# A change to a kernel

A Trainium2 kernel in raw Bass. Each change is traced through the code before it is run; then its result is given, and at the end why.

## The inputs

From the reference program:

~~~python
D_MODEL = 1024
BATCH = 1
SEQ = 512
DEPTH = 2
MEM_LEN = 256
Q_BLOCK = 128
MAX_GROUPS = 8
N_BRANCHES = 4
BRANCH_WIDTH = 256
MLA_HEADS = 4
MLA_NOPE = 64
MLA_ROPE = 32
MLA_V = 64
MLA_Q_RANK = 384
MLA_KV_RANK = 256
ROPE_THETA = 10000.0
SB_HEADS = 4
SB_HEAD_DIM = 64
FOX_HEADS = 4
FOX_HEAD_DIM = 64
MEM_HEADS = 4
MEM_HEAD_DIM = 64
MERGE_RANK = 128
RMS_EPS = 1e-6
LN_EPS = 1e-5
DEEPNORM_ALPHA = (2 * DEPTH) ** 0.25
DEEPNORM_BETA = (8 * DEPTH) ** -0.25
IN_SPLITS = (
    MLA_Q_RANK,
    MLA_KV_RANK,
    MLA_ROPE,
    3 * SB_HEADS * SB_HEAD_DIM,
    3 * FOX_HEADS * FOX_HEAD_DIM,
    FOX_HEADS,
    MEM_HEADS * MEM_HEAD_DIM,
    N_BRANCHES * BRANCH_WIDTH,
    MERGE_RANK,
)
IN_WIDTH = sum(IN_SPLITS)
HEAD_DIM = 64
GRID_W = 64
NQ_A = 4
NKV_A = 2
NQ_B = 4
NKV_B = 2
NH_C = 4
NQ_D = 4
NKV_D = 2
DIFF_DIM = HEAD_DIM // 2
BRANCH_W = 4 * HEAD_DIM
D_MIX = 4 * BRANCH_W
WINDOW = 128
NA_KH = 8
NA_KW = 16
EPS = 1e-6
NEG_INF = -1e30
_drawn_inputs = setup_inputs
def setup_inputs(seed=0):
    out = dict(first_inputs(seed))
    for name, value in second_inputs(seed + 1).items():
        if name != "x":
            out[name + "_2"] = value
    return out
def setup_inputs(seed=0):
    import zlib
    import numpy as np
    out = dict(_drawn_inputs(seed))
    spreads = {}
    factors = {'mem': 5.462,
     'mla_q_norm': 8.0,
     'mla_w_qb': 4.766,
     'mla_kv_norm': 8.0,
     'mla_w_kvb': 3.329,
     'fox_forget_bias': 3.524,
     'w_mem_kv': 5.187,
     'norm_g_2': 4.154,
     'qn_a_2': 8.0,
     'kn_a_2': 8.0,
     'sink_b_2': 8.0,
     'rpb_c_2': 8.0,
     'lam_q2_2': 4.734,
     'lam_k2_2': 8.0,
     'subln_d_2': 8.0,
     'final_g_2': 2.779}
    for name, (base, spread) in spreads.items():
        noise = np.random.default_rng([zlib.crc32(name.encode()), seed]).standard_normal(out[name].shape)
        drawn = base * np.exp(spread * noise) if base else spread * noise
        out[name] = __import__('jax').numpy.asarray(drawn.astype(out[name].dtype))
    for name, factor in factors.items():
        out[name] = (out[name] * factor).astype(out[name].dtype)
    return out
~~~

## The kernel

This version passes the check below. Parts that the changes do not touch are left out, as marked.

~~~python
import itertools
from contextlib import ExitStack
import numpy as np
import concourse.bass as bass
import concourse.mybir as mybir
F32 = mybir.dt.float32
F32R = mybir.dt.float32r
I32 = mybir.dt.int32
ALU = mybir.AluOpType
ACT = mybir.ActivationFunctionType
AXX = mybir.AxisListType.X
P = 128
S = 512
D = 1024
NEG = -1e30
ALPHA = 4 ** 0.25
TWO_PI = 2 * np.pi
MERGE_FIRST = (0, 1, 3)
# ... lines 19 to 25 stand in the diff
    at = 0
    def put(name, a):
        nonlocal at
        a = np.asarray(a, np.float32)
        if a.shape[0] < P:
            a = np.concatenate([a, np.zeros((P - a.shape[0], a.shape[1]), np.float32)])
        CONST_COLS[name] = (at, at + a.shape[1])
        at += a.shape[1]
        parts.append(a)
    p = np.arange(P)[:, None]
    c = np.arange(P)[None, :]
    put("ident", p == c)
    invf = (np.float64(10000.0) ** (-np.arange(0, 32, 2) / 32)).astype(np.float32)
# ... lines 39 to 63 left out
    put("after", np.concatenate([np.zeros((P, 384)), c >= p], 1))
    k = np.arange(3 * P)[None, :] - P
    put("window", np.where(np.abs(k - p) <= 128, 0.0, NEG))
# ... lines 67 to 70 left out
def rope_tables():
    t = np.arange(S)
    out = []
    def table(pos_of, d):
        inv = (np.float64(10000.0) ** (-np.arange(0, d, 2) / d)).astype(np.float32)
        rows_c, rows_s = [], []
        for r in range(P):
            ang = (pos_of(r).astype(np.float32) * inv[r % d % (d // 2)]).astype(np.float32).astype(np.float64)
            rows_c.append(np.cos(ang))
            rows_s.append(np.sin(ang))
        out.append(np.array(rows_c, np.float32))
        out.append(np.array(rows_s, np.float32))
# ... lines 83 to 88 left out
class Signal:
# ... lines 90 to 98 left out
    def at(self, key):
        return self.values.get(key, 0)
# ... lines 101 to 111 left out
class Waits:
    def __init__(self, e):
        self.e, self.seen = e, {}
    def wait_ge(self, signal, value):
        if self.seen.get(signal, 0) < value:
            self.seen[signal] = value
            self.e.wait_ge(signal.sem, value)
class Use:
    def __init__(self, slot, before):
        self.slot, self.before, self.ended = slot, before, {}
    def free(self):
        return self.before.ended.items() if self.before else ()
class Slot:
    def __init__(self, i):
        self.i, self.busy, self.latest, self.since = i, False, None, 0
    def take(self):
        assert not self.busy
        self.busy, self.latest = True, Use(self, self.latest)
        return self.latest
class Ring:
    def __init__(self, slots):
        self.slots = slots
    def take(self):
        return min((s for s in self.slots if not s.busy), key=lambda s: s.since).take()
GIVEN = itertools.count(1)
def give(*uses):
    for u in uses:
        u.slot.busy, u.slot.since = False, next(GIVEN)
# ... lines 140 to 145 left out
BEFORE = {"sb": "mem", "fox": "mla", "D": "A", "C": "B"}
PAIRED = ("A", "B", "D")
def keys_of(br, i):
    if br == "mem":
        return 0, 2
    if br in ("mla", "sb", "fox"):
        return 0, i + 1
    if br == "B":
        return max(0, i - 1), min(4, i + 2)
    return 0, 4
def head_at(br, c, half):
    return c + 2 * half if br in PAIRED else 2 * c + half
def output_spans(br, ih):
    out = []
    for j in range(keys_of(br, 3)[1]):
        ii = [i for i in (2 * ih, 2 * ih + 1) if keys_of(br, i)[0] <= j < keys_of(br, i)[1]]
        if ii:
            out.append((j, 128 * ii[0], 128 * ii[-1] + 128))
    return out
def cost_of(s):
# ... lines 166 to 183 stand in the diff
    out = []
    for l in range(2):
        memory = [(f"mkv{n}", 8, 256, l, 256 * n) for n in range(2)]
        out += (memory if l else []) + [("mq", 8, 256, l, 2212), ("g3", 8, 256, l, 3236)] + ([] if l else memory)
        out += [("cq0", 8, 256, l, 0), ("cq1", 8, 256, l, 256), ("ckr", 8, 256, l, 512), ("g0", 8, 256, l, 2468),
                ("qb", 3, 384, l, 0), ("kvb", 2, 512, l, 0)]
        out += [(n, 8, 256, l, c) for n, c in (("g1", 2724), ("sbq", 672), ("sbk", 928), ("sbv", 1184), ("g2", 2980),
                                               ("fq", 1440), ("fk", 1696), ("fv", 1952))]
        out.append(("mr", 8, 128, l, 3492))
        out += [("mga", 9, 128, l, 128 * m) for m in range(8)]
        out += [("mgb", 3, 512, l, 512 * m) for m in range(2)]
        out += [("wo", 8, 256, l, 256 * m) for m in range(4)]
    for l in range(2):
        for br, o in (("A", 0), ("B", 768), ("D", 2560), ("C", 1536)):
            names = ["q", "k", "v", "g"] if br == "C" else ["q", "kv", "g"]
            for i in [len(names) - 1] + list(range(len(names) - 1)):
                out.append((br + names[i], 8, 256, l, o + 256 * i))
        out += [("wo2a", 6, 256, l, 256 * m) for m in range(4)]
        out.append(("wo2b", 2, D, l, 0))
    return out
WEIGHTS = weights_in_order()
LOGS, TANHS, GATES = "natural_log_exp_and_others", "exp_and_others", "sigmoid_and_others"
FUNCTIONS = {"gate": (TANHS, GATES), "sqk": (GATES,), "qk": (LOGS, TANHS), "dqk": (LOGS, TANHS), "mtanh": (TANHS, GATES)}
FUNCTIONS.update((k, (LOGS,)) for k in ("rroot", "qnormed", "dsquares", "norm_x", "rms1", "foxgate", "lambdas"))
def plan(known):
    steps, measured, table = [], {}, [None]
    def put(kind, **at):
        sets = FUNCTIONS.get(kind)
        if sets and table[0] not in sets:
            table[0] = sets[0]
            steps.append(Step("set", name=sets[0]))
        if kind == "table" and at["n"] == 12:
            table[0] = LOGS
        steps.append(Step(kind, **at))
        return steps[-1]
    banks = [Slot(i) for i in range(8)]
    ALL, G, OB = Ring(banks), Ring(banks[0:3]), Ring(banks[7:8])
    GR, AT = [ALL], Ring(banks[3:7])
    TM, TA = Ring([Slot(i) for i in range(3)]), Ring([Slot(i) for i in range(3, 6)])
    TN, U = Ring([Slot(0)]), Ring([Slot(0), Slot(1)])
# ... lines 224 to 257 left out
    def pieces(ks, end, stop, **at):
        for k in range(len(ks)):
            over = k + 1 >= len(ks)
            put("mm", ks=ks[k:k + 1], k0=ks[0], first=at["start"] and k == 0, last=end and over, stop=stop and over,
                done=False, **at)
            if k + 1 < len(ks):
# ... lines 264 to 266 left out
    def gemm(mode, j, c0, c1, act, ks, n=S, tile=0, b=None, off=0, start=True, end=True, stop=True):
        if b is None:
            b = GR[0].take()
        yield from pieces(ks, end, stop, start=start, mode=mode, j=j, c0=c0, c1=c1, act=act, n=n, tile=tile, b=b, off=off)
        return b
    def advance_late(late):
        return [g for g in late if next(g, g) is not g]
    def opened(w, ep, between):
        held = [GR[0].take() for _ in range(2)]
        for half in range(2):
            for c in range(2):
                drain(gemm("fm", w, 128 * c, 128 * c + 128, ("x", ep), range(8), n=256, b=held[c], off=256 * half,
# ... lines 279 to 281 left out
        return held
# ... lines 283 to 288 left out
    def run(g):
        last = None
        for x in g:
            if x is not None:
                last = x
        return last
    def features(ep, i, src=()):
        for half in range(2):
            b = GR[0].take()
# ... lines 298 to 300 left out
    def gate(name, ep, br, l, between=None):
        w = wnext(name)
        held, u = opened(w, ep, between) if between else [], None
        for c in range(2):
            b = held[c] if held else (yield from gemm("fm", w, 128 * c, 128 * c + 128, ("x", ep), range(8)))
            u = u or U.take()
            put("gate", l=l, br=br, u=u, c=c, b=b)
            give(b)
            yield
        wdone(w)
        yield u
    def now():
        while clock[0] < len(steps):
            clock[1] += cost_of(steps[clock[0]])
            clock[0] += 1
# ... lines 316 to 376 stand in the diff
    def nothing():
        pass
    def recip(br, c, es, sm, rt):
        rt[c] = TA.take()
        put("recip", br=br, e=es, sm=sm, rt=rt[c])
        give(sm)
    def softmax_front(l, br, c, i, sm, rt):
# ... lines 384 to 390 stand in the diff
        give(*b)
        def mix():
            put("dmix", l=l, i=i, e=es, sm=sm, ta=ta)
# ... lines 394 to 400 stand in the diff
        give(*b)
# ... lines 402 to 408 stand in the diff
            put("out", l=l, br=br, c=c, b=ob, ta=ta, u=u, yc=yc)
            give(ta)
        return [u], f
    def step(g):
        x = next(g, g)
        return None if x is g else x or 0
    def rest_of(g):
        while step(g) is not None:
            pass
    def alongside(tag, main, fill, tail=iter(())):
        GR[0], AT.slots = (Ring(banks[0:2]), banks[2:7]) if tag[0] == "D" else (G, banks[3:7])
        total_m, total_f = known.get(tag, (20000, 60000))
        f, ready = 0, 0
        def fills():
            nonlocal f
            t = now()
            more = step(fill) is not None
# ... lines 426 to 432 stand in the diff
        while f < LEAD:
# ... lines 434 to 440 stand in the diff
            elif not fills():
                break
        def counted():
            n, r = m, ready
            while r is not None:
                yield r
                t = now()
                r = step(main)
                n += now() - t
            measured[tag] = n, f
        return counted()
    def finish_main(tail):
        rest_of(tail)
        GR[0] = ALL
    def chain(*gens):
        for g in gens:
            yield from g
# ... lines 458 to 461 left out
    def finish(chains):
        gens = [chain(*c) for c in chains]
        while gens:
            for g in list(gens):
                if next(g, g) is g:
                    gens.remove(g)
            tick()
    def proj_fm(name, l, br, part, ep, wide):
        w = wnext(name)
        for c in range(2):
            b = yield from gemm("fm", w, 128 * c, 128 * c + 128, ("x", ep), range(8))
# ... lines 473 to 476 left out
    def proj_tok(name, l, br, ep):
        w = wnext(name)
        for i in range(4):
            b = yield from gemm("tok", w, 0, 256, ("x", ep), range(8), tile=i)
# ... lines 481 to 501 left out
    def mla_proj(l, box):
        sq = []
        def take_tile(w, c0):
            b = yield from gemm("fm", w, c0, c0 + 128, ("x", l), range(8))
            tm = TM.take()
            put("raw", l=l, n=len(sq), b=b, tm=tm)
            give(b)
            sq.append(tm)
            yield
        def normed(grp, dim, gain):
            b = GR[0].take()
            for n in grp:
                put("squares", l=l, n=n, b=b, tm=sq[n], first=n == grp[0], last=n == grp[-1])
                give(sq[n])
            tm = TM.take()
            put("rroot", l=l, b=b, tm=tm, dim=dim)
            yield
            tn = TN.take()
            put("normed", l=l, b=b, tm=tm, tn=tn, dim=dim, grp=grp, gain=gain)
            give(b, tm, tn)
        w = wnext("cq0")
        yield from take_tile(w, 0)
        yield from take_tile(w, 128)
        wdone(w)
        w = wnext("cq1")
        yield from take_tile(w, 0)
        b = yield from gemm("fm", w, 128, 256, ("x", l), range(8))
# ... lines 529 to 533 left out
        sq.append(TM.take())
# ... lines 535 to 537 left out
        yield from take_tile(w, 0)
        next(norm_q, None)
        b = yield from gemm("fm", w, 128, 256, ("x", l), range(8))
# ... lines 541 to 546 left out
        g0 = gate("g0", l, "mla", l)
        for x in g0:
            if x is not None:
# ... lines 550 to 553 left out
        for c in range(2):
            b = yield from gemm("fm", w, 128 * c, 128 * c + 128, ("nq", l), range(3))
# ... lines 556 to 559 left out
        def turn_rope(part, src):
            b, t2 = GR[0].take(), TM.take()
            put("rope1", l=l, part=part, src=src, b=b, tm=t2)
            give(b, t2)
        b = yield from gemm("fm", w, 256, 384, ("nq", l), range(3))
        tm = TM.take()
# ... lines 566 to 571 left out
        for c in range(2):
            b = yield from gemm("fm", w, 128 * c, 128 * c + 128, ("nkv", l), range(2))
# ... lines 574 to 579 left out
        for i in range(4):
            b = yield from gemm("kvv", w, 256, 512, ("nkv", l), range(2), tile=i)
# ... lines 582 to 586 left out
        e_ = TM.take()
        put("foxgate", l=l, e=e_)
        give(e_)
    def gate_into(box, name, br, l):
        for x in gate(name, l, br, l):
            if x is not None:
                box["u"] = x
            yield
    def fox_proj(l, box):
        yield from gate_into(box, "g2", "fox", l)
        put("zeros", l=l)
        h = 0
        for part in ("q", "k"):
            n = 0
            for _ in proj_fm("f" + part, l, "fox", part, l, True):
# ... lines 602 to 607 left out
        yield from proj_tok("fv", l, "fox", l)
    def merge_term(l, m, n, w, k0, c0, first):
        b = yield from gemm("up", w, c0, c0 + 128, ("mr", l), (k0 + 2,))
        tm = TM.take()
# ... lines 612 to 614 left out
        b = yield from gemm("br", w, c0, c0 + 128, ("y", l, n), (k0, k0 + 1))
# ... lines 616 to 647 left out
    for l in range(2):
        w = wnext("mq")
        if l:
            held = [drain(gemm("fm", w, 128 * c, 128 * c + 128, ("x", l), range(8))) for c in range(2)]
        else:
            held = opened(w, l, lambda: last_features(l, *X))
# ... lines 654 to 660 left out
        if l == 0:
# ... lines 662 to 664 left out
            for _ in aside.pop():
# ... lines 666 to 668 left out
        tail = alongside(f"mem{l}", attention(l, "mem", softmax_front, out_gated(u, 6)), mla_proj(l, box))
        u_before, u, box = u, box["u"], {}
        def then(tail, *uses):
            yield from tail
            give(*uses)
        def sb_proj():
            yield from gate_into(box, "g1", "sb", l)
            yield from proj_fm("sbq", l, "sb", "q", l, False)
            yield from proj_fm("sbk", l, "sb", "k", l, True)
            yield from proj_tok("sbv", l, "sb", l)
        tail = then(tail, u_before)
        tail = alongside(f"mla{l}", attention(l, "mla", softmax_front, out_gated(u, 0)), sb_proj(), tail)
        u_before, u, box = u, box["u"], {}
        tail = alongside(f"sb{l}", attention(l, "sb", stick_front, out_gated(u, 2)), fox_proj(l, box), then(tail, u_before))
        u_before, u = u, box["u"]
        tail = then(tail, u_before)
        tail = alongside(f"fox{l}", attention(l, "fox", softmax_front, out_gated(u, 4)), merge_most(l), tail)
        finish_main(tail)
        give(u)
        X, X0 = [TT.take() for _ in range(4)], [ER.take() for _ in range(4)]
# ... lines 689 to 713 left out
        held = [drain(gemm("tok", w, 0, 256, ("m", l), range(6), tile=i, end=False, stop=False)) for i in range(4)]
        for i in range(4):
            out_tile(0, i, drain(gemm("tok", w, 0, 256, ("m", l), (6, 7), tile=i, b=held[i], start=False)))
# ... lines 717 to 723 left out
        pair = [wnext("wo") for _ in range(2)]
        st["hold"], late = True, []
        for i in range(4):
            for m in (2, 3):
                b = drain(gemm("tok", pair[m - 2], 0, 256, ("m", l), range(8), tile=i))
                advance_late(late)
# ... lines 730 to 737 left out
            late.append(settle(i))
        st["hold"] = False
        if l:
            for i in range(2):
                advance_late(late)
                run(features(2, i))
            while advance_late(late):
                pass
            give(*X, *X0)
        else:
            parts = mem_parts(1)
            for turned in ((0, 1), (2,), (3,), ()):
                next(parts)
                advance_late(late)
# ... lines 752 to 755 left out
    def project(l, br, box):
        ep = 2 + l
        for x in gate(br + "g", ep, br, l, (lambda: last_features(ep)) if br == "A" else None):
            if x is not None:
                box["u"] = x
            yield
        if br == "C":
            w = "Cq"
            yield from proj_fm("Cq", l, br, "q", ep, False)
            yield from proj_fm("Ck", l, br, "k", ep, True)
            yield from proj_tok("Cv", l, br, ep)
# ... lines 767 to 770 left out
        def beside(g):
            while True:
# ... lines 773 to 776 left out
                for x in list(sides):
                    if next(x, x) is x:
                        sides.remove(x)
                yield
        def behind(n, tm, sq):
            for _ in range(3):
                yield
            b, t2 = GR[0].take(), TM.take()
            put("rope2", l=l, br=br, n=n, src=tm, b=b, tm=t2)
            give(b, t2)
            if br == "A":
                b = GR[0].take()
                put("qsquares", l=l, n=n, b=b, sq=sq)
                yield
                tn = TN.take()
                put("qnormed", l=l, n=n, b=b, sq=sq, tn=tn, src=tm)
                give(b, tn, sq)
            give(tm)
            yield
        for n in range(3):
# ... lines 797 to 800 left out
            b = yield from beside(gemm("fm", w, c0, c0 + 128, ("x", ep), range(8)))
            tm = TM.take()
            sq = TM.take() if br == "A" else None
            put("pair", l=l, br=br, n=n, b=b, tm=tm, sq=sq)
            give(b)
            sides.append(behind(n, tm, sq))
            yield
        b = yield from beside(gemm("fm", w, 128, 256, ("x", ep), range(8)))
        for x in sides:
            for _ in x:
                pass
        wdone(w)
        tm = TM.take()
        put("vcopy", l=l, br=br, b=b, tm=tm)
        give(b)
        b = GR[0].take()
# ... lines 817 to 819 left out
    def out_partial(l, before):
        for m in range(4):
            w = wnext("wo2a")
            held = {}
            if m == 0:
                for i in range(2):
                    held[i] = yield from gemm("tok", w, 0, 256, ("y2", l), range(4), tile=i, end=False, stop=False)
                rest_of(before)
            for i in range(4):
                b = yield from gemm("tok", w, 0, 256, ("y2", l), range(4 if i in held else 0, 6), tile=i, b=held.get(i),
                                    start=i not in held)
                put("acc", l=l, m=m, i=i, b=b)
                give(b)
                yield
            wdone(w)
    for l in range(2):
# ... lines 836 to 859 stand in the diff
        for n, br in enumerate("ABDC"):
            u = box["u"]
            box = {}
            fill = project(l, "ABDC"[n + 1], box) if br != "C" else out_partial(l, tail)
            if br == "B":
# ... lines 865 to 871 stand in the diff
            def then(tail, u=u, br=br):
                yield from tail
                give(u)
                if br == "D":
                    put("growload", l=l)
            tail = then(tail)
        finish_main(tail)
        first["w"] = wnext("wo2b")
        X0, X = [ER.take() for _ in range(4)], [TT.take() for _ in range(4)]
        late = []
        def settle(i):
            if l == 0:
                put("xstore2", l=l, i=i, x=X[i])
# ... lines 885 to 890 left out
        for i in range(4):
            for m in range(2):
                b = part(i, m, 0)
                part(i, m, 1, b)
                put("sum", l=l, i=i, m=m, b=b, x=X[i])
                give(b)
            late.append(settle(i))
            advance_late(late)
            tick()
        wdone(first["w"])
        if l == 0:
            run(features(3, 0))
            while advance_late(late):
                pass
            run(features(3, 1))
        else:
            while advance_late(late):
# ... lines 908 to 921 left out
def build(nc, ctx, a, out):
    def sb(name, shape, dt=F32):
        return ctx.enter_context(nc.sbuf_tensor(name, shape, dt))
    cst = sb("cst", [P, CONSTS.shape[1]])
    xh, xl = sb("xh", [P, 8, S], F32R), sb("xl", [P, 8, S], F32R)
    yh, yl = sb("yh", [P, 8, S], F32R), sb("yl", [P, 8, S], F32R)
    wr = sb("wr", [P, 2, 2048])
    wh, wl = sb("wh", [P, 2, 2048], F32R), sb("wl", [P, 2, 2048], F32R)
    setA = sb("setA", [P, 5120])
    setB = sb("setB", [P, 4096])
    u = sb("u", [P, 2, 2, S])
    prob = sb("prob", [P, 3, 2048])
    tmp = sb("tmp", [P, 6, S])
    scr = sb("scr", [P, 2 * S])
    tbias = sb("tbias", [P, 2, 896])
    tabs = sb("tabs", [P, 2, S])
    par = sb("par", [P, 32])
    small = sb("small", [P, 3, 32])
    fz = sb("fz", [36, S])
    mrh, mrl = sb("mrh", [P, S], F32R), sb("mrl", [P, S], F32R)
    lam, sub, qna8, nsink = sb("lam", [P, 2]), sb("sub", [P, 2]), sb("qna8", [P, 2]), sb("nsink", [P, 2, 4])
    ls = sb("ls", [P, 4])
    stats = sb("stats", [P, 4, 36])
    banks = [ctx.enter_context(nc.psum_tensor(f"pb{i}", [P, S], F32)) for i in range(8)]
    def C(name, p0=0, p1=P):
        lo, hi = CONST_COLS[name]
        return cst[p0:p1, lo:hi]
    def mask_cols(name, lo, hi):
        b = CONST_COLS[name][0]
        return cst[:, b + lo:b + hi]
# ... lines 952 to 959 left out
    def sm(use, c, n=1):
        return small[:, use.slot.i, c:c + n]
    def gated(use):
        return u[:, use.slot.i, :, :]
# ... lines 964 to 976 left out
    xacc = setA[:, 0:4 * D].rearrange("p (t c) -> p t c", t=4)
    lnp = setA[:, 0:2 * D].rearrange("p (g c) -> p g c", g=2)
# ... lines 979 to 991 left out
    QKV = {"mem": (narrow(setB, 3072)[0], mk, mv), "mla": (*narrow(setA, 4096)[0:2], wide_a[2]), "sb": narrow(setB, 3072),
           "fox": wide_a, "A": paired(setA), "B": paired(setB), "C": narrow(setB, 2048), "D": paired(setA)}
    biases = [setB[:, 3072:3968], setA[:, 4096:4992], tbias[:, 0, :], tbias[:, 1, :]]
    ROT = {"A": ("rot16", 0), "B": ("rot32", 2), "D": ("rot16", 4)}
    SCALE = {"mla": float(96 ** -0.5)}
# ... lines 997 to 1005 left out
    def scratch(name):
        return nc.dram_tensor(name, (S, D), F32, kind="Internal").ap().rearrange("(t p) c -> p t c", p=P)
# ... lines 1008 to 1025 left out
    def weights(j, lo=False):
        _, kc, n = WEIGHTS[j][0:3]
        return (wl if lo else wh)[:, j % 2, 0:kc * n].rearrange("p (k c) -> p k c", k=kc)
# ... lines 1029 to 1062 left out
    def tensor_program(e):
# ... lines 1064 to 1069 left out
        def act_ready(act, k, upto):
# ... lines 1071 to 1081 left out
            elif what == "y":
                w.wait_ge(y_lo, y_lo.at(("out", act[1], "fox" if act[2] == 2 else "sb", 1)))
            elif what == "m":
                w.wait_ge(a_lo, a_lo.at(("merged", act[1], k)))
            elif what == "y2":
                w.wait_ge(y_lo, y_lo.at(("out", act[1], "B", 1)))
                if k >= 4:
                    w.wait_ge(a_lo, a_lo.at(("dsplit", act[1], k - 4)))
            elif what == "yc":
                w.wait_ge(y_lo, y_lo.at(("out", act[1], "C", act[2])))
        def heads_ready(l, br):
# ... lines 1093 to 1096 left out
            elif br == "mla":
                w.wait_ge(v_fn, v_fn.at(("rope1", l, "q")))
# ... lines 1099 to 1108 left out
        for s in STEPS:
# ... lines 1110 to 1138 left out
                act_ready(act, s["ks"][0], tile if mode == "tok" else (s["off"] + n) // 128 - 1)
# ... lines 1140 to 1172 left out
            elif k in ("qk", "sqk"):
                l, br, c, i = s["l"], s["br"], s["c"], s["i"]
                lo, hi = keys_of(br, i)
# ... lines 1176 to 1179 left out
                q_, k_, _ = QKV[br]
# ... lines 1181 to 1198 left out
            elif k == "dqk":
# ... lines 1200 to 1204 left out
                q_, k_, _ = QKV["D"]
# ... lines 1206 to 1210 left out
            elif k == "turn":
                br, i, b, p = s["br"], s["i"], s["b"], s["e"]
                lo, hi = keys_of(br, i)
# ... lines 1214 to 1217 left out
                elif br == "sb":
                    w.wait_ge(v_att, v_att.at(("sticks", p)))
# ... lines 1220 to 1225 left out
            elif k == "rturn":
# ... lines 1227 to 1229 left out
                w.wait_ge(v_att, v_att.at(("recip", s["rt"])))
# ... lines 1231 to 1233 left out
                t.then_inc(aux.sem, aux.mark(b, ends=(s["rt"],)))
            elif k == "pv":
                l, br, c, ih, b = s["l"], s["br"], s["c"], s["ih"], s["b"]
# ... lines 1237 to 1248 left out
                t.then_inc(heado.sem, heado.mark(b, *([("heado", l, br, c)] if ih else []), ends=s["t"]))
# ... lines 1250 to 1295 left out
    def scalar_program(e):
# ... lines 1297 to 1299 left out
        for s in STEPS:
# ... lines 1301 to 1341 left out
            elif k == "head" and s["part"] == "k":
# ... lines 1343 to 1351 left out
                else:
                    if br == "sb":
                        w.wait_ge(y_lo, y_lo.at(("normed", l, 4)))
                        w.wait_ge(v_fn, v_fn.at(("rope1", l, "q")))
# ... lines 1356 to 1362 left out
            elif k == "gate":
# ... lines 1364 to 1367 left out
                act(gated(s["u"])[:, c, :], bank(b), ACT.Tanh, 0.5).then_inc(a_fn.sem, a_fn.mark(("gate", s["u"], c)))
# ... lines 1369 to 1422 left out
            elif k == "xload":
# ... lines 1424 to 1427 left out
                w.wait_ge(heado, heado.at(("heado", l, "fox", 1)))
# ... lines 1429 to 1436 left out
                if l:
                    e.dma_start(grow, bcast(a["norm_g_2"], 0, D)).then_inc(d_res.sem, d_res.mark())
                e.dma_start(lnp[:, 0, :], bcast(a["ln_gain"], l, D)).then_inc(d_res.sem, d_res.mark())
                e.dma_start(lnp[:, 1, :], bcast(a["ln_bias"], l, D)).then_inc(d_res.sem, d_res.mark(("ln", l)))
# ... lines 1441 to 1452 left out
            elif k == "rms1":
# ... lines 1454 to 1459 left out
                else:
                    w.wait_ge(v_fn, v_fn.at(("sum", ep - 3, i, 1)))
# ... lines 1462 to 1465 left out
                act(st[:, 32:33], st[:, 30:31], ACT.Ln, 1.0 / D, C("eps6")).then_inc(a_fn.sem, a_fn.mark())
                w.wait_ge(a_fn, a_fn.n)
                act(st[:, 32:33], st[:, 32:33], ACT.Exp, -0.5).then_inc(a_fn.sem, a_fn.mark(("rmsroot", ep, i)))
            elif k == "qk":
                l, br, c, i = s["l"], s["br"], s["c"], s["i"]
                lo, hi = keys_of(br, i)
# ... lines 1472 to 1482 left out
                if br == "B" and i == 3:
                    for half in range(2):
                        t = act(sm(s["sm"], 24 + 4 * half, 4), sm(s["sm"], 4 * half, 4), ACT.Exp, 1.0,
                                pcol(f"sink{l}", head_at("B", c, half)))
                        t.then_inc(a_att.sem, a_att.mark(("sink", s["sm"])))
# ... lines 1488 to 1512 left out
            elif k == "turn" and s["half"]:
                lo, hi = keys_of(s["br"], s["i"])
# ... lines 1515 to 1521 left out
            elif k == "out":
                l, br, c = s["l"], s["br"], s["c"]
                w.wait_ge(v_fn, v_fn.at(("gated", s["ta"])))
# ... lines 1525 to 1549 left out
            elif k == "accload":
                l = s["l"]
                w.wait_ge(heado, heado.at(("heado", l, "D", 1)))
# ... lines 1553 to 1555 left out
            elif k == "growload":
                l = s["l"]
                w.wait_ge(v_fn, v_fn.at(("dgated", l, 1)))
                w.wait_ge(a_lo, a_lo.at(("dsplit", l, 1)))
                src = bcast(a["norm_g_2"], 1, D) if l == 0 else bcast(a["final_g_2"].unsqueeze(0), 0, D)
                e.dma_start(grow, src).then_inc(d_res.sem, d_res.mark(("grow", l)))
            elif k == "dgate":
                w.wait_ge(v_fn, v_fn.at(("dout", s["l"], s["c"])))
                for g, v in s["ta"].free():
                    w.wait_ge(g, v)
                act(tm(s["ta"]), tmpz[:, :], ACT.Square).then_inc(a_fn.sem, a_fn.mark(("square", s["ta"])))
# ... lines 1567 to 1572 left out
            elif k == "dsplit":
# ... lines 1574 to 1576 left out
                e.copy(yh[:, 4 + c, :], tmpz[:, :]).then_inc(a_hi.sem, a_hi.mark(("dsplit", l, c)))
    def vector_program(e):
        w = Waits(e)
        def newton_wide(o, v, dim, tn, *key):
# ... lines 1581 to 1589 left out
            e.tensor_tensor(o, o, x, ALU.mult).then_inc(v_fn.sem, v_fn.mark(*key, ends=(tn,)))
# ... lines 1591 to 1607 left out
        for s in STEPS:
# ... lines 1609 to 1733 left out
                t = e.tensor_copy(QKV["mla"][0][:, s["c"], :], bank(s["b"]))
# ... lines 1735 to 1741 left out
            elif k == "rope1":
# ... lines 1743 to 1751 left out
                if part == "k":
                    t = e.tensor_tensor(k_rope[64:128, :], kp[64:128, :], t2[64:128, :], ALU.add)
                    t.then_inc(v_fn.sem, v_fn.mark(("rope1", l, "k"), ends=(s["tm"],)))
                else:
                    for c in range(2):
                        r = slice(64 * c, 64 * c + 64)
                        t = e.tensor_tensor(q_rope[64:128, c, :], src[r, :], t2[r, :], ALU.add)
                        t.then_inc(v_fn.sem, v_fn.mark(("rope1", l, "q"), ends=(s["tm"], s["src"])))
# ... lines 1760 to 1780 left out
            elif k == "mterm":
# ... lines 1782 to 1784 left out
                if s["first"]:
                    w.wait_ge(heado, heado.at(("heado", l, "sb", 1)))
# ... lines 1787 to 1835 left out
            elif k == "qk":
                l, br, c, i = s["l"], s["br"], s["c"], s["i"]
                lo, hi = keys_of(br, i)
# ... lines 1839 to 1841 left out
                for half, (b, p) in enumerate(zip(s["b"], s["e"])):
# ... lines 1843 to 1858 left out
                    e.tensor_tensor_reduce(probs(p)[:, 0:n], ps, m, -SCALE.get(br, 1.0), least, ALU.add, ALU.min, nm).then_inc(
                        v_att.sem, v_att.mark(("max", b), ("masked", l, br, c), ends=(b,)))
            elif k == "recip":
                sums = sm(s["sm"], 8, 8)
                if s["br"] == "B":
                    w.wait_ge(a_att, a_att.at(("sink", s["sm"])))
                    e.tensor_tensor(sums, sums, sm(s["sm"], 24, 8), ALU.add).then_inc(v_att.sem, v_att.mark())
# ... lines 1866 to 1873 left out
                t = e.tensor_copy(tm(s["rt"]).rearrange("p (i h c) -> p i h c", i=4, h=2), src)
                t.then_inc(v_att.sem, v_att.mark(("recip", s["rt"]), ends=(s["sm"],)))
# ... lines 1876 to 1891 left out
                    t = e.scalar_tensor_tensor(ratio, ratio, lam[:, l:l + 1], sm(s["sm"], 8 + x), ALU.mult, ALU.mult)
# ... lines 1893 to 1896 left out
            elif k == "sticks":
                n = 128 * (s["i"] + 1)
                for p, use in zip(s["e"], s["ta"]):
                    x, lo, d, dg = tm(use)[:, 0:n], tmpz[:, 0:n], probs(p)[:, 0:n], slice(n - 128, n)
# ... lines 1901 to 1906 left out
                    t = e.scalar_tensor_tensor(d[:, dg], mask_cols("after", 384, 512), 1.0, d[:, dg], ALU.is_lt, ALU.mult)
# ... lines 1908 to 1910 left out
                    t.then_inc(v_att.sem, v_att.mark(("sticks", p)))
            elif k == "turn" and not s["half"]:
                lo, hi = keys_of(s["br"], s["i"])
# ... lines 1914 to 1920 left out
            elif k == "rturn":
                l, c, b, x = s["l"], s["c"], s["b"], s["u"]
                w.wait_ge(aux, aux.at(b))
                if s["br"] == "D":
                    if c:
                        w.wait_ge(a_hi, a_hi.at(("dsplit", l, c - 1)))
                        w.wait_ge(a_lo, a_lo.at(("dsplit", l, c - 1)))
# ... lines 1928 to 1931 left out
                t.then_inc(v_fn.sem, v_fn.mark(("scaled", l, s["br"], c), ends=(b,)))
            elif k == "out":
# ... lines 1934 to 1937 left out
                w.wait_ge(v_fn, v_fn.at(("gate", s["u"], c) if br == "sb" else ("scaled", l, br, c)))
                t = e.scalar_tensor_tensor(tm(ta), bank(b), 0.5, gated(s["u"])[:, c, :], ALU.mult, ALU.mult)
                t.then_inc(v_fn.sem, v_fn.mark(("gated", ta), ends=(b, s["u"])))
# ... lines 1941 to 1951 left out
            elif k == "rope2":
                l, br, n, b = s["l"], s["br"], s["n"], s["b"]
                src, t2 = tm(s["src"]), tm(s["tm"])
                q_, k_, _ = QKV[br]
# ... lines 1956 to 1970 left out
            elif k == "qnormed":
                l, n, x, src = s["l"], s["n"], tm(s["sq"]), tm(s["src"])
                q_, k_, _ = QKV["A"]
# ... lines 1974 to 1992 left out
            elif k == "dout":
                l, c, b = s["l"], s["c"], s["b"]
                w.wait_ge(heado, heado.at(b))
                w.wait_ge(v_fn, v_fn.at(("scaled", l, "D", c)))
                t = e.tensor_tensor(tmpz[:, :], bank(b), tmpz[:, :], ALU.mult)
                t.then_inc(v_fn.sem, v_fn.mark(("dout", l, c), ends=(b,)))
            elif k == "dgate":
# ... lines 2000 to 2004 left out
                t.then_inc(v_fn.sem, v_fn.mark(("dgate", l, c), ends=(s["u"],)))
# ... lines 2006 to 2009 left out
            elif k == "dsplit":
                l, c = s["l"], s["c"]
                w.wait_ge(v_fn, v_fn.at(("dnewton", s["ta"])))
                w.wait_ge(v_fn, v_fn.at(("dgate", l, c)))
                z = tmpz[:, :]
                e.tensor_tensor(z, z, tm(s["ta"]), ALU.mult).then_inc(v_fn.sem, v_fn.mark(("dgated", l, c), ends=(s["ta"],)))
                w.wait_ge(a_hi, a_hi.at(("dsplit", l, c)))
                t = e.tensor_tensor(yl[:, 4 + c, :], z, yh[:, 4 + c, :].bitcast(F32), ALU.subtract)
                t.then_inc(a_lo.sem, a_lo.mark(("dsplit", l, c)))
            elif k == "sum":
# ... lines 2020 to 2026 left out
                t.then_inc(v_fn.sem, v_fn.mark(("sum", l, i, m), ends=(b,)))
    def gpsimd_program(e):
# ... lines 2029 to 2033 left out
        for s in STEPS:
# ... lines 2035 to 2045 left out
            elif k == "zeros":
                l = s["l"]
                own()
                w.wait_ge(heado, heado.at(("heado", l, "mla", 1)))
                e.memset(QKV["fox"][0], 0.0).then_inc(p_fn.sem, p_fn.mark())
                w.wait_ge(p_fn, p_fn.n)
                e.memset(QKV["fox"][1], 0.0).then_inc(p_fn.sem, p_fn.mark(("zeros", l)))
# ... lines 2053 to 2081 left out
    def sync_program(e):
# ... lines 2083 to 2086 left out
        for s in STEPS:
# ... lines 2088 to 2128 left out
            elif k == "xstore2":
                l, i, x = s["l"], s["i"], s["x"]
                w.wait_ge(v_fn, v_fn.at(("sum", 0, i, 1) if l == 0 else ("rms2", 4, i)))
                t = e.dma_start(XS[l + 3][:, i, :], xres[:, i, :])
                t.then_inc(d_store.sem, d_store.mark(("x", l + 3), ends=(x,)))
            elif k == "tabs":
                l, br = s["l"], s["br"]
                if br == "A":
                    w.wait_ge(v_fn, v_fn.at(("turned", 0, "D", 2) if l else ("rope1", 1, "q")))
# ... lines 2138 to 2163 left out
    def _(e):
        sync_program(e)
    @block.tensor
    def _(e):
        tensor_program(e)
    @block.vector
    def _(e):
        vector_program(e)
    @block.scalar
    def _(e):
        scalar_program(e)
    @block.gpsimd
    def _(e):
# ... lines 2177 to 2198 left out
~~~

## The check

Each version is built for the chip and then run in the instruction-level simulator with its race detector on. The run must end, and the outputs must be finite and agree with the reference within bounds. A version can fail by a data race, a semaphore race, a deadlock, NaN or inf, wrong values, a read of memory that it has not written, or a refusal by the build. The simulator fills memory that was never written with NaN and refuses most reads of bytes that still belong to an earlier tile. The race detector takes semaphore waits and drains, with what follows from them, as order. Queue order serves between TensorE's matmuls and transposes, except in the row-tile case below; on another engine it does not order a compute instruction's write after an earlier compute instruction's read, whatever the distance. It also counts as data races, when nothing orders them, two engines on one PSUM bank and 32-partition quadrant, reads included; two matmuls from different row tiles of one tiling mode into one bank and quadrant; and two Pool instructions in which different Q7 cores both read or both write the same 16 partitions, the cores being counted from each operand's start partition. A wait on an engine's compute instruction covers its earlier compute instructions. Most reads of SBUF or PSUM bytes last written under another tensor's name are refused, padding included.

## Change 1, to the kernel above

~~~diff
--- before.py
+++ after.py
@@ -19,7 +19,8 @@
 CONST_COLS = {}
 LEAD = 4500
 SPARE = {"D": 12000}
-EXPS = {"sb": 7000, "D": 7000}
+EXPS = {"sb": 7000, "D": 7500}
+MIDS = {"sb": 1500, "D": 4000}
 COPIES = 1600
 def constants():
     parts = []
@@ -166,18 +167,21 @@
     k = s.kind
     if k == "mm":
         n = s["n"] if s["mode"] in ("fm", "up", "br") else s["c1"] - s["c0"] if s["mode"] != "kvv" else 256
-        return len(s["ks"]) * 3 * n * 0.451
+        return len(s["ks"]) * 3 * (14 + 0.414 * n)
     if k in ("qk", "sqk"):
         lo, hi = keys_of(s["br"], s["i"])
-        return 128 * (hi - lo) * (3.36 if s["br"] in ("mla", "fox") else 1.68)
+        n = 128 * (hi - lo)
+        return 3.35 * n if s["br"] == "fox" else (200 + 1.64 * n) * (2 if s["br"] == "mla" else 1)
     if k == "turn":
         lo, hi = keys_of(s["br"], s["i"])
         return 109 * (hi - lo)
     if k == "pv":
-        return sum(1.68 * (hi - lo) for _, lo, hi in output_spans(s["br"], s["ih"]))
+        return sum(1.64 * (hi - lo) for _, lo, hi in output_spans(s["br"], s["ih"]))
     if k in ("rturn", "vturn", "feat"):
         return 436
-    if k in ("dqk", "squares", "rope1", "rope2", "qsquares", "dsquares"):
+    if k == "dqk":
+        return 1036
+    if k in ("squares", "rope1", "rope2", "qsquares", "dsquares"):
         return 860
     return 0
 def weights_in_order():
@@ -316,61 +320,59 @@
         return clock[1]
     clock = [0, 0]
     def attention(l, br, front, finish):
-        later, sm, rt, tt, ob = [], {}, {}, {}, {}
+        later, sm, rt, tt, ob, owed = [], {}, {}, {}, {}, []
         def advance():
             for fs in list(later):
                 fs.pop(0)()
                 if not fs:
                     later.remove(fs)
-        def back(c, i, es, ready, mid):
-            yield ready
+        def turns_of(c, i, es):
             for half in range(2):
                 if i % 2 == 0:
                     tt[half] = TT.take()
                 b = AT.take()
                 put("turn", l=l, br=br, c=c, i=i, half=half, b=b, e=es[half], t=tt[half])
                 give(b, es[half])
-                if half == 0:
-                    yield 0
-                    mid()
-            copied = now() + COPIES
             advance()
             if i == 3 and br != "sb":
-                yield 0
                 b = AT.take()
                 put("rturn", l=l, br=br, c=c, b=b, rt=rt[c], u=us[0])
                 give(b, rt[c])
             if i % 2:
-                yield copied
+                owed.append((c, i, tt[0], tt[1]))
+        def outputs(which):
+            for c, i, t0, t1 in which:
+                owed.remove((c, i, t0, t1))
                 if i == 1:
                     ob[c] = OB.take()
-                put("pv", l=l, br=br, c=c, ih=i // 2, b=ob[c], t=(tt[0], tt[1]))
-                give(tt[0], tt[1])
+                put("pv", l=l, br=br, c=c, ih=i // 2, b=ob[c], t=(t0, t1))
+                give(t0, t1)
                 if i == 3:
                     rest = finish(l, br, c, ob[c])
                     give(ob[c])
                     if rest:
                         later.append(rest)
-            yield 0
         us, finish = finish
-        before, late = None, None
+        before = None
         for c in range(2):
             if br != "sb":
                 sm[c] = SM.take()
             for i in range(4):
-                es, mid, after = front(l, br, c, i, sm.get(c), rt)
+                ripe = list(owed)
+                if before:
+                    turns_of(*before)
+                outputs(ripe)
+                es, mid = front(l, br, c, i, sm.get(c), rt)
                 ready = now() + EXPS.get(br, 4000)
-                yield 0
-                if late:
-                    late()
-                if before:
-                    yield from back(*before, mid)
-                else:
-                    mid()
-                before, late = (c, i, es, ready), after
-        if late:
-            late()
-        yield from back(*before, nothing)
+                yield -(now() + MIDS.get(br, 3000))
+                mid()
+                yield ready
+                before = c, i, es
+        ripe = list(owed)
+        turns_of(*before)
+        outputs(ripe)
+        yield now() + COPIES
+        outputs(list(owed))
         while later:
             yield now() + 2500
             advance()
@@ -384,7 +386,7 @@
         b, es = (AT.take(), AT.take()), (ER.take(), ER.take())
         put("qk", l=l, br=br, c=c, i=i, b=b, e=es, sm=sm)
         give(*b)
-        return es, (lambda: recip(br, c, es, sm, rt)) if i == 3 else nothing, None
+        return es, (lambda: recip(br, c, es, sm, rt)) if i == 3 else nothing
     def diff_front(l, br, c, i, sm, rt):
         b, es, ta = tuple(AT.take() for _ in range(4)), (ER.take(), ER.take()), (TA.take(), TA.take())
         put("dqk", l=l, c=c, i=i, b=b, e=es, sm=sm, ta=ta)
@@ -394,7 +396,7 @@
             give(*ta)
             if i == 3:
                 recip(br, c, es, sm, rt)
-        return es, mix, None
+        return es, mix
     def stick_front(l, br, c, i, sm, rt):
         b, es, ta = (AT.take(), AT.take()), (ER.take(), ER.take()), (TA.take(), TA.take())
         put("sqk", l=l, br=br, c=c, i=i, b=b, ta=ta, e=es)
@@ -402,7 +404,7 @@
         def sticks():
             put("sticks", i=i, e=es, ta=ta)
             give(*ta)
-        return es, sticks, None
+        return es, sticks
     def out_gated(u, yc):
         def f(l, br, c, ob):
             ta = TA.take()
@@ -426,7 +428,7 @@
             f += now() - t
             return more
         while ready is not None:
-            if now() >= ready or f > LEAD:
+            if now() >= abs(ready) or f > LEAD:
                 ready = step(tail)
             else:
                 fills()
@@ -434,7 +436,7 @@
             fills()
         f0, m, ready, span = f, 0, 0, max(total_f - LEAD - SPARE.get(tag[0], 8000), 1)
         while True:
-            if ready is not None and now() >= ready and (f - f0) * total_m >= m * span:
+            if ready is not None and now() >= abs(ready) and (ready < 0 or (f - f0) * total_m >= m * span):
                 t = now()
                 ready = step(main)
                 m += now() - t
@@ -836,24 +838,26 @@
         box, tail = {}, iter(())
         run(project(l, "A", box))
         first = {}
-        def out_diff(l, br, c, ob):
-            put("dout", l=l, c=c, b=ob)
-            if c:
-                put("accload", l=l)
-            ta = TA.take()
-            put("dgate", l=l, c=c, u=u, ta=ta)
-            held = []
-            def scaled():
-                held.append(GR[0].take())
-                put("dsquares", l=l, c=c, b=held[0], ta=ta)
-            def corrected():
-                tn = TN.take()
-                put("dnewton", l=l, c=c, b=held[0], ta=ta, tn=tn)
-                give(held[0], tn)
-            def gated():
-                put("dsplit", l=l, c=c, ta=ta)
-                give(ta)
-            return [nothing, scaled, corrected, gated]
+        def out_diff(u):
+            def f(l, br, c, ob):
+                put("dout", l=l, c=c, b=ob)
+                if c:
+                    put("accload", l=l)
+                ta = TA.take()
+                put("dgate", l=l, c=c, u=u, ta=ta)
+                held = []
+                def scaled():
+                    held.append(GR[0].take())
+                    put("dsquares", l=l, c=c, b=held[0], ta=ta)
+                def corrected():
+                    tn = TN.take()
+                    put("dnewton", l=l, c=c, b=held[0], ta=ta, tn=tn)
+                    give(held[0], tn)
+                def gated():
+                    put("dsplit", l=l, c=c, ta=ta)
+                    give(ta)
+                return [scaled, corrected, gated]
+            return f
         def part(i, m, k, b=None):
             fresh = b is None
             return drain(gemm("tok2", first["w"], 512 * m, 512 * m + 512, ("yc", l, k), (k,), tile=i, b=b, start=fresh))
@@ -865,7 +869,7 @@
                 for h in range(4):
                     put("bias", l=l, h=h)
             if br == "D":
-                att = attention(l, br, diff_front, ([u], out_diff))
+                att = attention(l, br, diff_front, ([u], out_diff(u)))
             else:
                 att = attention(l, br, softmax_front, out_gated(u, {"A": 0, "B": 2, "C": 6}[br]))
             tail = alongside(f"{br}{l}", att, fill, tail)
~~~

### Trace

1. Hunks in order.
   - Constants: `EXPS["D"]` becomes 7500 and `MIDS` is new. These are plan-time delays only.
   - `cost_of`: new estimates, plan time only.
   - `attention`: `back` is split into `turns_of` and `outputs`, with an `owed` list. This moves `turn`, `rturn`, `pv` and the finish in the step order, and touches the TT, AT, OB, ER, TA and SM rings.
   - The three fronts return pairs, not triples.
   - `alongside`: `abs(ready)`, and a negative value skips the pacing test.
   - `out_diff`: becomes a factory over `u`, and its list loses the leading `nothing`.
   - The D call passes `out_diff(u)`.

2. Costs. `now()` only chooses interleaving, so a fault needs an order that breaks a ring or a wait. The tight point is the forced tail: `if now() >= abs(ready) or f > LEAD`. One 512-column piece cost 3·512·0.451 = 693 and now costs 3·(14 + 212) = 678. Seven pieces give 4746 > 4500 (before, 4849), and six give 4068. In both versions the tail is forced through after the seventh piece. A gate's `U.take()` follows its eighth, so the earlier branch's U slot is given first. The same count keeps `merge_most`'s first `br` products behind sb's final `out`.

3. The new loop by hand, for c=0.
   - i=0: front, mid.
   - i=1: turns(0,0), front.
   - i=2: turns(0,1) appends (0,1) after `ripe` was copied, so there is no `pv` yet.
   - i=3: `ripe=[(0,1)]`; turns(0,2), then `pv` ih=0 takes bank 7; front; mid with `recip`.
   - c=1, i=0: turns(0,3), `rturn`.
   - c=1, i=1: turns(1,0), then `pv` (0,3), finish, bank 7 given.
   - c=1, i=3: `pv` (1,1) takes bank 7 again.
   - End: turns(1,3), `rturn`, a yield, `pv` (1,3).

   OB is never taken while busy. `owed.remove` changes `owed` while the loop runs over a copied list, so iteration is safe.

4. Does TT run out? At i=3, `turns_of(c,2)` takes two slots while the pair from i=0 and 1 is still owed: four held, where the old code held two. `X0, X = [ER.take() for _ in range(4)], [TT.take() for _ in range(4)]` takes four at once, so the ring has at least four. The next main starts only after `while ready is not None` has exhausted the former tail, so two attentions never hold TT together. Some of X's gives (lines 752 to 755, 908 to 921) are left out; the printed `give(*X, *X0)`, under `if l:`, shows them handed back there, and the left-out ones likely do the same. Reuse of a slot still goes through `Use.free()`, ended by `pv` with `ends=s["t"]`.

5. ER and AT. The old order took a new `es` before the former pair was turned, so four were held. The new order turns first, so two. D's front takes four AT banks of `banks[2:7]`. If D spills into C's phase, `banks[3:7]` is still four, and each bank is given right after its `put`.

6. TA has three slots. In D, finish for c=0 takes one at (1,1), and the front there takes two: three exactly. `dmix` gives both before `recip` takes `rt`. At (1,2) and (1,3) again one plus two. In turns(1,3) `advance()` gives the finish slot before `rturn` gives `rt`. No take meets an empty ring.

7. Does removing `nothing` break D's finish order? Vector `rturn` with c=1 waits on `("dsplit", l, c - 1)`, so `dsplit` c=0 must come earlier in the steps or Vector waits on itself. The finish is at (1,1). The advances are `scaled` in turns(1,1), `corrected` in turns(1,2), `gated` in turns(1,3), and `rturn` follows that `advance()` in the same call. The finish moved one turn later and the list lost one entry, so the alignment is kept.

8. `tmpz` now lives from `rturn` c=0 to `dout` c=0 across `dmix` (1,0), which formerly preceded that `rturn`. Does `dmix` write it? Its full body is left out. In the old order `dmix` (1,1) to (1,3) already ran between `dout` and `dsplit`, which reads `tmpz` again, so a `dmix` that wrote it would have spoiled the values there. Other branches, except sb, scale `gated(u)` per c, and there `out` waits on `("scaled", l, br, c)`.

9. Late binding. D's last `pv` can run in C's phase, when the loop has rebound `u`. The old `out_diff` read that outer name; `out_diff(u)` fixes D's slot. `then(tail, u=u, br=br)` gives it only after the tail, so `dgate` reads a held slot.

10. GR. In D it is banks 0 and 1: project C holds at most one, `scaled` one. In C, `out_partial` holds two, then `rest_of(before)` runs `scaled` on the third of `banks[0:3]`. Enough. `dnewton` takes and gives TN at once.

11. `accload` writes `xacc` over `setA`, D's operands. It waits on heado `("heado", l, "D", 1)`, the last `pv`, now possibly later but still put before. The check says a wait on an engine's compute instruction covers its earlier compute instructions. `growload` still follows the whole tail, so the order of `d_res` marks is unchanged, and `acc` follows `rest_of(before)`.

12. Negative `ready`. `step` returns it as is, and `now()+MIDS` is never zero. `counted` passes it on, both comparisons use `abs`, and `rest_of` tests only None. `late` was None from every front, so dropping it loses no step. The pair unpacking matches all three fronts.

13. PSUM. Every moved access still takes its bank through a ring and the same per-bank waits. The Trainium skill says two engines on one bank and quadrant collide; `aux.at(b)` and `heado.at(b)` precede the printed Vector reads.

14. No ring empties, no wait points at a later step, and no buffer loses its guard on the printed lines. The riskiest new access is the TT pair written while the earlier pair is still unread, closed by the four slots and the `ends=s["t"]` mark. Next is `rturn` c=1 on `tmpz`, closed by `advance()` before it. The forecast is a pass, with doubt left for the hidden ring sizes.

Verdict before the run: it passes the check (chance of passing: 84 in 100).

### Result

The version passed the check. It also gave the right result on a Trainium2 chip.

## Why change 1 passed

A near version deadlocked:

~~~text
DeadlockException: Deadlock detected!
simulate(): machine quiescent with 10 timeline(s) still parked — deadlock:
  Core 0: DVE waits for ACT, ACT waits for DVE.
  Core 0: DVE is stuck at I-11951 (EventSemaphore, just before kernel.py:1930): a_hi (Sem107) is 80 and must be >= 81. ACT I-14634 (TensorCopy, kernel.py:1579) would add 1, but comes 2 instructions after I-14631, where ACT is stuck; 19 more instructions would add to it.
[cut]
~~~

From that version to this one:

~~~diff
--- before.py
+++ after.py
@@ -839,22 +839,24 @@
         run(project(l, "A", box))
         first = {}
-        def out_diff(l, br, c, ob):
-            put("dout", l=l, c=c, b=ob)
-            if c:
-                put("accload", l=l)
-            ta = TA.take()
-            put("dgate", l=l, c=c, u=u, ta=ta)
-            held = []
-            def scaled():
-                held.append(GR[0].take())
-                put("dsquares", l=l, c=c, b=held[0], ta=ta)
-            def corrected():
-                tn = TN.take()
-                put("dnewton", l=l, c=c, b=held[0], ta=ta, tn=tn)
-                give(held[0], tn)
-            def gated():
-                put("dsplit", l=l, c=c, ta=ta)
-                give(ta)
-            return [nothing, scaled, corrected, gated]
+        def out_diff(u):
+            def f(l, br, c, ob):
+                put("dout", l=l, c=c, b=ob)
+                if c:
+                    put("accload", l=l)
+                ta = TA.take()
+                put("dgate", l=l, c=c, u=u, ta=ta)
+                held = []
+                def scaled():
+                    held.append(GR[0].take())
+                    put("dsquares", l=l, c=c, b=held[0], ta=ta)
+                def corrected():
+                    tn = TN.take()
+                    put("dnewton", l=l, c=c, b=held[0], ta=ta, tn=tn)
+                    give(held[0], tn)
+                def gated():
+                    put("dsplit", l=l, c=c, ta=ta)
+                    give(ta)
+                return [scaled, corrected, gated]
+            return f
         def part(i, m, k, b=None):
             fresh = b is None
@@ -868,5 +870,5 @@
                     put("bias", l=l, h=h)
             if br == "D":
-                att = attention(l, br, diff_front, ([u], out_diff))
+                att = attention(l, br, diff_front, ([u], out_diff(u)))
             else:
                 att = attention(l, br, softmax_front, out_gated(u, {"A": 0, "B": 2, "C": 6}[br]))
~~~

The easiest place to break was Vector's `rturn` for branch D with `c` = 1, which overwrites `tmpz` and first runs `w.wait_ge(a_hi, a_hi.at(("dsplit", l, c - 1)))`. So the `dsplit` for `c` = 0 must stand earlier in the steps.

The new `attention` puts the `pv` that finishes `c` = 0 at iteration (1,1), after `turns_of(1,0)`. Only three calls of `advance()` remain before that `rturn`: in `turns_of` for (1,1), (1,2) and (1,3). `return [scaled, corrected, gated]` fits them exactly, and in `turns_of` `advance()` precedes the `rturn`.

The near version kept `return [nothing, scaled, corrected, gated]`. Its `gated` fell to a fourth `advance()`, after `rturn` and after the finish of `c` = 1. DVE then waited for `a_hi` 81 with the count at 80, and the message names the ACT `TensorCopy` that would add it, two instructions behind the place where ACT is stuck. ACT likely waits there for the `dout` of `c` = 1, which DVE issues after `rturn`; the message does not name that wait.

In the kernel before the change the same four entries were right: the `pv` ran in the same `back` as its turn, one turn earlier. The rule, that each engine runs its steps in order, is seen in the code and in the message.

The trace in hindsight. Step 7 decided it: finish at (1,1), then `scaled`, `corrected` and `gated` at turns (1,1), (1,2) and (1,3), with `rturn` after that last `advance()`. A recount agrees, and it is the alignment that the near version lacks. Step 14 ranked the TT pair above this `rturn`; the run exposed the `rturn`.

Step 2 rested partly on left-out lines of `pieces` and `merge_most`, step 8 on the left-out body of `dmix`, step 13 on left-out waits. The pass settles those doubts for this plan. What the late-bound `u` of step 9 would have done is not run: the near version deadlocked first.

To carry over. When a step-order change moves the point at which a list of deferred calls is registered, count the remaining calls of `advance()` before the first step that waits for the last entry, and compare that with the length of the list.
